# Filler matmuls on the tensor engine in the two waits around the router logits, ahead of the h2 transposes

A Trainium2 kernel in raw Bass, reviewed for correctness before it was run.

## The reference

~~~python
import math
import jax, jax.numpy as jnp
from jax import lax
import numpy as np
D_MODEL = 1024
BATCH = 1
SEQ = 256
DEPTH = 1
DEC_BATCH = 8
DEC_SEQ = 8
PAST_LEN = 1024
PAGE_SIZE = 128
H_A = 4
DK_A = 64
DV_A = 2 * DK_A
ROPE_THETA = 10000.0
Q_BLOCK = 128
H_M = 4
DH_M = 128
CONV_W = 4
M_CHUNK = 64
N_EXP = 32
TOP_K = 4
D_FF = D_MODEL
SWIGLU_LIMIT = 7.0
SWIGLU_ALPHA = 1.702
MOE_BLOCK = 128
EPS = 1e-6
W_QA = H_A * 2 * DK_A
W_VA = H_A * DV_A
W_M = H_M * DH_M
SPLIT_SIZES = (W_QA, W_QA, W_VA, W_M, W_M, W_M, W_M, 2 * H_M, D_MODEL, D_MODEL)
D_IN = sum(SPLIT_SIZES)
SPLIT_POINTS = tuple(sum(SPLIT_SIZES[: i + 1]) for i in range(len(SPLIT_SIZES) - 1))
kernel_name = "hybrid_diffattn_mlstm_moe_adaln_step"
F32 = jnp.float32
def rmsnorm(x, g):
    xf = x.astype(F32)
    y = xf * lax.rsqrt(jnp.mean(xf * xf, axis=-1, keepdims=True) + EPS)
    return (y * g.astype(F32)).astype(x.dtype)
def rope(x, pos):
    half = DK_A // 2
    inv = ROPE_THETA ** (-jnp.arange(half, dtype=F32) * 2.0 / DK_A)
    ang = pos.astype(F32)[:, None] * inv[None, :]
    cos = jnp.cos(ang)[None, :, None, None, :]
    sin = jnp.sin(ang)[None, :, None, None, :]
    xf = x.astype(F32)
    x1, x2 = xf[..., :half], xf[..., half:]
    return jnp.concatenate([x1 * cos - x2 * sin, x2 * cos + x1 * sin], axis=-1).astype(x.dtype)
def diff_attend(q, k, v, q_pos, k_pos, lam):
    s = jnp.einsum('bqhcd,bkhcd->bhcqk', q, k, preferred_element_type=F32) * (DK_A ** -0.5)
    mask = k_pos[None, :] <= q_pos[:, None]
    p = jax.nn.softmax(jnp.where(mask, s, -jnp.inf), axis=-1)
    a = p[:, :, 0] - lam * p[:, :, 1]
    return jnp.einsum('bhqk,bkhd->bqhd', a, v.astype(F32))
def causal_conv(u, buf, w, b):
    T = u.shape[1]
    full = jnp.concatenate([buf.astype(u.dtype), u], axis=1)
    out = sum(full[:, j:j + T] * w[j] for j in range(CONV_W)) + b
    return jax.nn.silu(out), full[:, -(CONV_W - 1):]
def mlstm_chunkwise(q, k, v, log_i, log_f, C0, n0, m0):
    B, T, H, D = q.shape
    L = M_CHUNK if T % M_CHUNK == 0 else T
    nc = T // L
    def to_chunks(a):
        a = a.reshape((B, nc, L) + a.shape[2:])
        return jnp.moveaxis(jnp.moveaxis(a, 1, 0), 3, 2)
    tri = jnp.tril(jnp.ones((L, L), dtype=bool))
    def step(carry, xs):
        C, n, m = carry
        qc, kc, vc, li, lf = xs
        b = jnp.cumsum(lf, axis=-1)
        logD = jnp.where(tri, b[..., :, None] - b[..., None, :] + li[..., None, :], -jnp.inf)
        inter = b + m[..., None]
        mt = jnp.maximum(inter, jnp.max(logD, axis=-1))
        S = jnp.einsum('bhtd,bhsd->bhts', qc, kc) * jnp.exp(logD - mt[..., None])
        ei = jnp.exp(inter - mt)
        num = ei[..., None] * jnp.einsum('bhtd,bhde->bhte', qc, C) + jnp.einsum('bhts,bhse->bhte', S, vc)
        den = ei * jnp.einsum('bhtd,bhd->bht', qc, n) + jnp.sum(S, axis=-1)
        h = num / jnp.maximum(jnp.abs(den), jnp.exp(-mt))[..., None]
        g = b[..., -1:] - b + li
        bl = b[..., -1] + m
        m_new = jnp.maximum(bl, jnp.max(g, axis=-1))
        wg = jnp.exp(g - m_new[..., None])
        decay = jnp.exp(bl - m_new)
        C_new = decay[..., None, None] * C + jnp.einsum('bhs,bhsd,bhse->bhde', wg, kc, vc)
        n_new = decay[..., None] * n + jnp.einsum('bhs,bhsd->bhd', wg, kc)
        return (C_new, n_new, m_new), h
    xs = (to_chunks(q), to_chunks(k), to_chunks(v), to_chunks(log_i), to_chunks(log_f))
    (C, n, m), hs = lax.scan(step, (C0.astype(F32), n0.astype(F32), m0.astype(F32)), xs)
    hs = jnp.swapaxes(jnp.moveaxis(hs, 0, 1), 2, 3).reshape(B, T, H, D)
    return hs, C, n, m
def mixer(h, p, lam_init, pos, past, conv_buf, C0, n0, m0):
    B, T, _ = h.shape
    z = h @ p['w_in']
    qa, ka, va, qm, km, vm, om, ifm, ga, gb = jnp.split(z, SPLIT_POINTS, axis=-1)
    qa = rope(qa.reshape(B, T, H_A, 2, DK_A), pos)
    ka = rope(ka.reshape(B, T, H_A, 2, DK_A), pos)
    va = va.reshape(B, T, H_A, DV_A)
    lam = (jnp.exp(jnp.sum(p['lambda_q1'].astype(F32) * p['lambda_k1'].astype(F32)))
           - jnp.exp(jnp.sum(p['lambda_q2'].astype(F32) * p['lambda_k2'].astype(F32))) + lam_init)
    if past is None:
        nb = T // Q_BLOCK
        def one_block(i):
            qs = lax.dynamic_slice_in_dim(qa, i * Q_BLOCK, Q_BLOCK, axis=1)
            qp = lax.dynamic_slice_in_dim(pos, i * Q_BLOCK, Q_BLOCK)
            return diff_attend(qs, ka, va, qp, pos, lam)
        o = lax.map(one_block, jnp.arange(nb))
        o = jnp.moveaxis(o, 0, 1).reshape(B, T, H_A, DV_A)
    else:
        k_all = jnp.concatenate([past[0].astype(ka.dtype), ka], axis=1)
        v_all = jnp.concatenate([past[1].astype(va.dtype), va], axis=1)
        o = diff_attend(qa, k_all, v_all, pos, jnp.arange(k_all.shape[1]), lam)
    o = rmsnorm(o, p['g_subln']) * (1.0 - lam_init)
    qk, new_buf = causal_conv(jnp.concatenate([qm, km], axis=-1), conv_buf, p['w_conv'], p['b_conv'])
    qm2, km2 = jnp.split(qk.astype(F32), 2, axis=-1)
    q = qm2.reshape(B, T, H_M, DH_M)
    k = km2.reshape(B, T, H_M, DH_M) * (DH_M ** -0.5)
    v = vm.astype(F32).reshape(B, T, H_M, DH_M)
    gates = ifm.astype(F32) + p['b_gates'].astype(F32)
    log_i = gates[..., :H_M]
    log_f = jax.nn.log_sigmoid(gates[..., H_M:])
    hm, C, n, m = mlstm_chunkwise(q, k, v, log_i, log_f, C0, n0, m0)
    hm = rmsnorm(hm, p['g_mnorm']) * jax.nn.sigmoid(om.astype(F32)).reshape(B, T, H_M, DH_M)
    ya = o.reshape(B, T, W_VA).astype(h.dtype) @ p['w_up_a']
    yb = hm.reshape(B, T, W_M).astype(h.dtype) @ p['w_up_b']
    y = (jax.nn.sigmoid(ga) * ya + jax.nn.sigmoid(gb) * yb) @ p['w_out']
    return y, (ka, va, new_buf, C, n, m)
def moe(h, p):
    B, T, D = h.shape
    xt = h.reshape(-1, D)
    N = xt.shape[0]
    A = N * TOP_K
    logits = (xt @ p['w_router']).astype(F32) + p['b_router'].astype(F32)
    topv, topi = lax.top_k(logits, TOP_K)
    wts = jax.nn.softmax(topv, axis=-1)
    flat_e = topi.reshape(-1).astype(jnp.int32)
    flat_tok = jnp.repeat(jnp.arange(N, dtype=jnp.int32), TOP_K)
    flat_w = wts.reshape(-1)
    order = jnp.argsort(flat_e)
    se = flat_e[order]
    counts = jnp.bincount(flat_e, length=N_EXP)
    padded = (counts + MOE_BLOCK - 1) // MOE_BLOCK * MOE_BLOCK
    pad_end = jnp.cumsum(padded)
    pad_start = pad_end - padded
    start = jnp.cumsum(counts) - counts
    dest = pad_start[se] + jnp.arange(A, dtype=jnp.int32) - start[se]
    nblk = -(-(A + N_EXP * (MOE_BLOCK - 1)) // MOE_BLOCK)
    P = nblk * MOE_BLOCK
    tok_slot = jnp.full((P,), N, jnp.int32).at[dest].set(flat_tok[order])
    w_slot = jnp.zeros((P,), F32).at[dest].set(flat_w[order])
    blk_exp = jnp.minimum(jnp.searchsorted(pad_end, jnp.arange(nblk) * MOE_BLOCK, side='right'), N_EXP - 1)
    xpad = jnp.concatenate([xt, jnp.zeros((1, D), xt.dtype)], axis=0)
    def run(args):
        tok, w, e = args
        xb = xpad[tok]
        gu = xb @ p['w_gu'][e] + p['b_gu'][e]
        gate = jnp.minimum(gu[:, :D_FF], SWIGLU_LIMIT)
        up = jnp.clip(gu[:, D_FF:], -SWIGLU_LIMIT, SWIGLU_LIMIT)
        act = (up + 1.0) * gate * jax.nn.sigmoid(SWIGLU_ALPHA * gate)
        return (act @ p['w_down'][e] + p['b_down'][e]).astype(F32) * w[:, None]
    yb = lax.map(run, (tok_slot.reshape(nblk, MOE_BLOCK), w_slot.reshape(nblk, MOE_BLOCK), blk_exp))
    out = jnp.zeros((N + 1, D), F32).at[tok_slot].add(yb.reshape(P, D))
    return out[:N].astype(h.dtype).reshape(B, T, D)
def layer(x, c, p, lam_init, pos, past, conv_buf, C0, n0, m0):
    mod = (jax.nn.silu(c) @ p['w_ada'] + p['b_ada'])[:, None, :]
    sh1, sc1, gt1, sh2, sc2, gt2 = jnp.split(mod, 6, axis=-1)
    h = rmsnorm(x, p['g_norm1']) * (1.0 + sc1) + sh1
    y, st = mixer(h, p, lam_init, pos, past, conv_buf, C0, n0, m0)
    x = x + gt1 * y
    h = rmsnorm(x, p['g_norm2']) * (1.0 + sc2) + sh2
    x = x + gt2 * moe(h, p)
    return x, st
def setup_inputs(seed: int = 0) -> dict:
    key = jax.random.key(seed)
    ks = iter(jax.random.split(key, 48))
    n_pages = PAST_LEN // PAGE_SIZE
    n_pool = (5 * DEC_BATCH * n_pages + 3) // 4
    def nrm(shape, s):
        return jax.random.normal(next(ks), shape, F32) * s
    perm = jax.random.permutation(next(ks), n_pool)[: DEC_BATCH * n_pages]
    b_gates = jnp.concatenate([
        nrm((DEPTH, H_M), 0.1),
        jnp.broadcast_to(jnp.linspace(3.0, 6.0, H_M, dtype=F32), (DEPTH, H_M)) + nrm((DEPTH, H_M), 0.01)], axis=-1)
    return {
        'x_prompt': nrm((BATCH, SEQ, D_MODEL), 1.0),
        'x_sample': nrm((DEC_BATCH, DEC_SEQ, D_MODEL), 1.0),
        'c_prompt': nrm((BATCH, D_MODEL), 1.0),
        'c_sample': nrm((DEC_BATCH, D_MODEL), 1.0),
        'cache_k': nrm((DEPTH, n_pool, PAGE_SIZE, H_A, 2, DK_A), 1.0),
        'cache_v': nrm((DEPTH, n_pool, PAGE_SIZE, H_A, DV_A), 1.0),
        'state_conv': nrm((DEPTH, DEC_BATCH, CONV_W - 1, 2 * W_M), 1.0),
        'state_C': nrm((DEPTH, DEC_BATCH, H_M, DH_M, DH_M), 0.05),
        'state_n': nrm((DEPTH, DEC_BATCH, H_M, DH_M), 0.05),
        'state_m': nrm((DEPTH, DEC_BATCH, H_M), 0.5),
        'page_table': perm.reshape(DEC_BATCH, n_pages).astype(jnp.int32),
        'w_ada': nrm((DEPTH, D_MODEL, 6 * D_MODEL), 0.5 * D_MODEL ** -0.5),
        'b_ada': nrm((DEPTH, 6 * D_MODEL), 0.01),
        'g_norm1': 1.0 + nrm((DEPTH, D_MODEL), 0.02),
        'g_norm2': 1.0 + nrm((DEPTH, D_MODEL), 0.02),
        'w_in': nrm((DEPTH, D_MODEL, D_IN), D_MODEL ** -0.5),
        'b_gates': b_gates,
        'lambda_q1': nrm((DEPTH, DK_A), 0.1),
        'lambda_k1': nrm((DEPTH, DK_A), 0.1),
        'lambda_q2': nrm((DEPTH, DK_A), 0.1),
        'lambda_k2': nrm((DEPTH, DK_A), 0.1),
        'g_subln': 1.0 + nrm((DEPTH, DV_A), 0.02),
        'w_conv': nrm((DEPTH, CONV_W, 2 * W_M), CONV_W ** -0.5),
        'b_conv': nrm((DEPTH, 2 * W_M), 0.01),
        'g_mnorm': 1.0 + nrm((DEPTH, H_M, DH_M), 0.02),
        'w_up_a': nrm((DEPTH, W_VA, D_MODEL), W_VA ** -0.5),
        'w_up_b': nrm((DEPTH, W_M, D_MODEL), W_M ** -0.5),
        'w_out': nrm((DEPTH, D_MODEL, D_MODEL), D_MODEL ** -0.5),
        'w_router': nrm((DEPTH, D_MODEL, N_EXP), D_MODEL ** -0.5),
        'b_router': nrm((DEPTH, N_EXP), 0.01),
        'w_gu': nrm((DEPTH, N_EXP, D_MODEL, 2 * D_FF), D_MODEL ** -0.5),
        'b_gu': nrm((DEPTH, N_EXP, 2 * D_FF), 0.01),
        'w_down': nrm((DEPTH, N_EXP, D_FF, D_MODEL), D_FF ** -0.5),
        'b_down': nrm((DEPTH, N_EXP, D_MODEL), 0.01),
        'g_final': 1.0 + nrm((D_MODEL,), 0.02),
    }
def reference(x_prompt, x_sample, c_prompt, c_sample, cache_k, cache_v, state_conv, state_C, state_n, state_m,
              page_table, w_ada, b_ada, g_norm1, g_norm2, w_in, b_gates, lambda_q1, lambda_k1, lambda_q2, lambda_k2,
              g_subln, w_conv, b_conv, g_mnorm, w_up_a, w_up_b, w_out, w_router, b_router, w_gu, b_gu, w_down,
              b_down, g_final):
    B, S, _ = x_prompt.shape
    Bd, Td, _ = x_sample.shape
    past_len = page_table.shape[1] * PAGE_SIZE
    pos_p = jnp.arange(S, dtype=jnp.int32)
    pos_s = past_len + jnp.arange(Td, dtype=jnp.int32)
    hp, hs = x_prompt, x_sample
    kp_l, vp_l, bp_l, Cp_l, np_l, mp_l = [], [], [], [], [], []
    ks_l, vs_l, bs_l, Cs_l, ns_l, ms_l = [], [], [], [], [], []
    for l in range(DEPTH):
        p = dict(w_ada=w_ada[l], b_ada=b_ada[l], g_norm1=g_norm1[l], g_norm2=g_norm2[l], w_in=w_in[l],
                 b_gates=b_gates[l], lambda_q1=lambda_q1[l], lambda_k1=lambda_k1[l], lambda_q2=lambda_q2[l],
                 lambda_k2=lambda_k2[l], g_subln=g_subln[l], w_conv=w_conv[l], b_conv=b_conv[l],
                 g_mnorm=g_mnorm[l], w_up_a=w_up_a[l], w_up_b=w_up_b[l], w_out=w_out[l], w_router=w_router[l],
                 b_router=b_router[l], w_gu=w_gu[l], b_gu=b_gu[l], w_down=w_down[l], b_down=b_down[l])
        lam_init = 0.8 - 0.6 * math.exp(-0.3 * l)
        hp, (kp, vp, bp, Cp, np_, mp) = layer(
            hp, c_prompt, p, lam_init, pos_p, None,
            jnp.zeros((B, CONV_W - 1, 2 * W_M), hp.dtype), jnp.zeros((B, H_M, DH_M, DH_M), F32),
            jnp.zeros((B, H_M, DH_M), F32), jnp.zeros((B, H_M), F32))
        past = (cache_k[l][page_table].reshape(Bd, past_len, H_A, 2, DK_A),
                cache_v[l][page_table].reshape(Bd, past_len, H_A, DV_A))
        hs, (ksn, vsn, bsn, Csn, nsn, msn) = layer(
            hs, c_sample, p, lam_init, pos_s, past, state_conv[l], state_C[l], state_n[l], state_m[l])
        kp_l.append(kp); vp_l.append(vp); bp_l.append(bp); Cp_l.append(Cp); np_l.append(np_); mp_l.append(mp)
        ks_l.append(ksn); vs_l.append(vsn); bs_l.append(bsn); Cs_l.append(Csn); ns_l.append(nsn); ms_l.append(msn)
    y_prompt = rmsnorm(hp, g_final)
    y_sample = rmsnorm(hs, g_final)
    return (y_prompt, y_sample,
            jnp.stack(kp_l), jnp.stack(vp_l), jnp.stack(bp_l), jnp.stack(Cp_l), jnp.stack(np_l), jnp.stack(mp_l),
            jnp.stack(ks_l), jnp.stack(vs_l), jnp.stack(bs_l), jnp.stack(Cs_l), jnp.stack(ns_l), jnp.stack(ms_l))
_drawn_inputs = setup_inputs
def setup_inputs(seed=0):
    import zlib
    import numpy as np
    out = dict(_drawn_inputs(seed))
    spreads = {}
    factors = {'g_norm2': 3.003,
     'lambda_q2': 8.0,
     'lambda_k2': 6.34,
     'g_subln': 8.0,
     'b_conv': 3.433,
     'g_mnorm': 8.0,
     'b_router': 6.78,
     'b_gu': 8.0,
     'b_down': 58.91,
     'g_final': 8.68}
    for name, (base, spread) in spreads.items():
        noise = np.random.default_rng([zlib.crc32(name.encode()), seed]).standard_normal(out[name].shape)
        drawn = base * np.exp(spread * noise) if base else spread * noise
        out[name] = __import__('jax').numpy.asarray(drawn.astype(out[name].dtype))
    for name, factor in factors.items():
        out[name] = (out[name] * factor).astype(out[name].dtype)
    return out
~~~

## The kernel before

This version passed the check below.

Parts that the change does not touch are left out, as marked.

~~~python
from contextlib import ExitStack
import concourse.bass as bass
import numpy as np
from concourse import mybir
F32 = mybir.dt.float32
BF16 = mybir.dt.bfloat16
I32 = mybir.dt.int32
U32 = mybir.dt.uint32
ALU = mybir.AluOpType
ACT = mybir.ActivationFunctionType
AX = mybir.AxisListType.X
P = 128
D = 1024
KT = D // P
TP = 256
NB, TD = 8, 8
TS = NB * TD
NT = TP + TS
TILES = [(0, 128), (128, 128), (256, 64)]
H = 4
DK = 64
PAGES, PAGE = 8, 128
N_POOL = 80
NE = 32
TOPK = 4
FF = 1024
EPS = 1e-6
LAM_INIT = 0.8 - 0.6
LIMIT, ALPHA = 7.0, 1.702
BIG = -1e30
RING = 6
LANDED_APART = (5,)
LANDINGS = len(LANDED_APART)
PIECES = 4
REGION = 18120
UNIT = 4096
SLOTS = 32
GROUPS = P // SLOTS
WIDE = FF // GROUPS
ROUNDS = -(-NT // SLOTS)
MAX_BLOCKS = NE + NT * TOPK // SLOTS
AT_EXPERT = 64
N_LIST = MAX_BLOCKS + 1
AT_COLUMN = AT_EXPERT + N_LIST
AT_BLOCKS = AT_COLUMN + N_LIST
AT_LATER = AT_BLOCKS + NE
AT_ROUND = AT_LATER + 1
AT_STEP = AT_ROUND + N_LIST
AT_ORDER = AT_STEP + N_LIST
N_INTS = AT_ORDER + NE
def const_pack():
# ... lines 52 to 64 left out
    blk128[:TS] = blk
    put("ident", np.eye(P, dtype=np.float32))
    put("causal", np.concatenate([le, np.ones((P, P), np.float32), le, blk128], 1))
    put("iota", np.tile(i.astype(np.float32), (P, 1)))
    put("valid", np.stack([np.ones(P), np.ones(P), i < TS], 1).astype(np.float32))
    put("blkind", (s[:, None] // TD == np.arange(NB)[None, :]).astype(np.float32))
    put("expert_hot", np.concatenate([np.tile(np.eye(NE), (4, 1)), np.zeros((4 * NE, 1))],
# ... lines 72 to 96 left out
    put("carry", np.tile(np.where(start, 0, 1).astype(np.float32), (H, 1)))
    put("drop", np.tile(np.where(start, BIG, 0).astype(np.float32), (H, 1)))
    late = n
    put("before", (i[:, None] < i[None, :]).astype(np.float32))
    put("slots", np.tile(np.arange(SLOTS), (P, 1)).astype(np.float32))
    put("slot_place", ((i % SLOTS)[:, None] + 1 + SLOTS * np.arange(ROUNDS)[None, :]).astype(np.float32))
    put("round_start", np.tile(np.repeat(-1.0 - SLOTS * np.arange(ROUNDS), NE), (P, 1)).astype(np.float32))
# ... lines 104 to 109 left out
    put("rounds", np.tile(np.arange(1, ROUNDS) * SLOTS + 0.5, (P, 1)).astype(np.float32))
    return np.concatenate(cols, 1), at, keep, late
def build(nc, I, O, const_at, n_const, n_keep, n_late):
    ctx = ExitStack()
    with ctx:
        def sb(name, shape, dt=F32):
            return ctx.enter_context(nc.sbuf_tensor(name, shape, dt))
        def sem(name):
            return ctx.enter_context(nc.semaphore(name))
# ... lines 119 to 129 left out
        hmT = sb("hmT", [P, H, NT])
        region = sb("region", [P, REGION + KT * NT])
        hT = region[:, REGION:REGION + KT * NT].rearrange("p (k t) -> p k t", k=KT)
        ints = sb("ints", [1, N_INTS], I32)
        psum = ctx.enter_context(nc.psum_tensor("psum", [P, 8, 512], F32))
# ... lines 135 to 141 left out
        class Area:
            def __init__(self, start):
                self.at = start
            def take(self, *shape):
                m = int(np.prod(shape))
                v = region[:, self.at:self.at + m]
                self.at += m
                assert self.at <= REGION, self.at
# ... lines 150 to 156 left out
        A = Area(front_area.at)
# ... lines 158 to 165 left out
        B = Area(A.at - H * PAGES * PAGE)
        x_tok = B.take(3, D)
        c_rows = B.take(D)
        B = Area(A.at - H * PAGES * PAGE)
# ... lines 170 to 182 left out
        M = Area(front_area.at)
# ... lines 184 to 216 left out
        G = Area(front_area.at)
        sg = G.take(KT, NT)
        mT = G.take(KT, NT)
        E = Area(0)
# ... lines 221 to 267 left out
        x1_sq = Area(REGION - KT * NT).take(KT, NT)
        landing = [region[:, REGION + KT * NT - UNIT:REGION + KT * NT]]
        assert E.at <= REGION - KT * NT
        pos = E.take(3, ROUNDS * NE)
# ... lines 272 to 280 left out
        LAM, NLAM, COEF, GS = small[:, 0:4], small[:, 4:5], small[:, 5:6], small[:, 6:7]
        MX, LS, RC = small[:, 8:12], small[:, 12:16], small[:, 16:20]
        M0 = small[0:H, 20:29]
        pool_word = small[0:1, 40:48]
        BG = small[0:H, 29:30]
        EPS_COL = small[:, 48:49]
        pool_act = small[0:1, 49:50]
        BF = small[32:32 + H, 30:31]
        SC = small[:, 32:40]
# ... lines 290 to 454 left out
        W_IN = I["w_in"]
        PIECE = {"q": 0, "k": 512, "v": 1024, "qm": 1536, "km": 2048, "vm": 2560, "om": 3072,
# ... lines 457 to 480 left out
        KEY_PAGES = {"act": (0, 1, 5, 7), "dve": (2, 3, 4, 6)}
        B_GATE, B_UP, B_Y, B_HG, B_SUM = 0, 1, 2, 3, 4
        block = ctx.enter_context(nc.Block())
        @block.tensor
        def _(pe):
            def mm(out, lhsT, rhs, start, stop):
                return pe.matmul(out, lhsT, rhs, start=start, stop=stop, skip_group_check=True)
            ident = const("ident")
            ones = const("causal")[:, P:2 * P]
            LOW, HIGH, ALLB = (0, 1, 2, 3), (4, 5, 6, 7), (0, 1, 2, 3, 4, 5, 6, 7)
# ... lines 491 to 493 left out
            for k in range(KT):
                last = pe.transpose(out[:, 9 * k:9 * k + 9], c_rows[0:9, P * k:P * k + P], ident[0:9, 0:9])
            last.then_inc(full_sem("cT"), 1)
            pe.wait_ge(x_in, 48)
            for j, (t0, n) in enumerate(TILES):
                for half in range(2):
                    out = claim(pe, ALLB, "xT", j, half)
                    for i in range(4):
                        k = 4 * half + i
                        last = pe.transpose(out[:, P * i:P * i + n], x_tok[0:n, j, P * k:P * k + P],
                                            ident[0:n, 0:n])
                    last.then_inc(full_sem("xT", j, half), 1)
            CHUNK = [slice(32 * c, 32 * c + 32) for c in range(4)]
# ... lines 507 to 526 left out
            def turn_ada(g):
                pe.wait_ge(*drained("ada", g))
                out = claim(pe, ALLB, "adaT", g)
                for q in range(4):
                    last = pe.transpose(out[:, P * q:P * q + P], ada_rows[g][:, P * q:P * q + P], ident)
                last.then_inc(full_sem("adaT", g), 1)
            pe.wait_ge(*drained("cT"))
# ... lines 534 to 540 left out
            out = claim(pe, ALLB, "vec")
            pe.transpose(out[:, 0:117], vec_rows[0:117, :], ident[0:117, 0:117]).then_inc(full_sem("vec"), 1)
            ada(0, (0,))
            sum_squares()
# ... lines 545 to 566 left out
            def turn_heads(name, j):
# ... lines 568 to 571 left out
                for h in range(H):
                    last = pe.transpose(out[:, P * h:P * h + n], src[0:n, P * h:P * h + P], ident[0:n, 0:n])
                last.then_inc(full_sem(name + "T", j), 1)
            token_major("q", LOW)
# ... lines 576 to 611 left out
            for i, (h, qb) in enumerate(items):
# ... lines 613 to 617 left out
                for t in range(qb + 1):
                    last = pe.transpose(out[:, P * t:P * t + P], s_pair[:, i % 2, 0, P * t:P * t + P], ident)
                last.then_inc(full_sem("aT", i), 1)
                if i:
                    att_values(i - 1)
            att_values(len(items) - 1)
            def turn_keys(b, pages=range(PAGES)):
                pe.wait_ge(*landed(("K", b)))
                kc = unit(("K", b), PAGES)
                for g in pages:
                    out = claim(pe, (0, 1), "kTb", b, g)
                    for h in range(H):
                        last = pe.transpose(out[:, P * h:P * h + P], kc[:, g, P * h:P * h + P], ident)
                    last.then_inc(full_sem("kTb", b, g), 1)
                if pages[-1] == PAGES - 1:
                    last_use[("K", b)] = full("kTb", b, PAGES - 1)
            HEAD = [slice(32 * h, 32 * h + 32) for h in range(H)]
# ... lines 635 to 641 left out
                                  kTb[:, h, 512 * half:512 * half + 512], True, True)
                    last.then_inc(full_sem("Sd", b, half), 1)
                out = claim(pe, (2,), "Sn", b)
                for h in range(H):
                    last = mm(out[HEAD[h], 0:TS], q_blocks[:, b, HEAD[h]], kT[:, h, TP:NT], True, True)
                last.then_inc(full_sem("Sn", b), 1)
            pe.wait_ge(q_blocked, 1)
            turn_keys(0)
            dec_scores(0)
            turn_keys(1)
            for b in range(NB):
                pe.wait_ge(dec_exp, b + 1)
                for half in range(2):
                    out = claim(pe, (6 + half,), "pT", b, half)
                    for i in range(4):
                        g = 4 * half + i
                        last = pe.transpose(out[:, P * i:P * i + P], p_dec[:, P * g:P * g + P], ident)
                    last.then_inc(full_sem("pT", b, half), 1)
                out = claim(pe, (3,), "pTn", b)
                pe.transpose(out[0:TS, 0:P], p_dec[:, PAGES * PAGE:PAGES * PAGE + TS], ident)\
                    .then_inc(full_sem("pTn", b), 1)
                if b + 1 < NB:
                    dec_scores(b + 1)
                if b + 2 < NB:
                    turn_keys(b + 2, range(0, 2))
                pe.wait_ge(*landed(("V", b)))
                vc = unit(("V", b), PAGES)
                for half in range(2):
                    pe.wait_ge(*drained("pT", b, half))
                out = claim(pe, (3,), "od", b)
                for g in range(PAGES):
                    for h in range(H):
                        mm(out[HEAD[h], 0:P], pT_dec[:, g, HEAD[h]], vc[:, g, P * h:P * h + P], g == 0, False)
                for h in range(H):
                    last = mm(out[HEAD[h], 0:P], pTn[0:TS, HEAD[h]], va[0:TS, 2, P * h:P * h + P],
                              False, True)
                last.then_inc(full_sem("od", b), 1)
                last_use[("V", b)] = full("od", b)
                if b + 2 < NB:
                    turn_keys(b + 2, range(2, PAGES))
                pe.wait_ge(*drained("od", b))
                out = claim(pe, (3,), "odT", b)
                pe.transpose(out[:, 0:P], o_rows, ident).then_inc(full_sem("odT", b), 1)
            pe.wait_ge(o_squared, 1)
            for h in range(H):
                out = claim(pe, LOW, "oss", h)
                mm(out[:, 0:NT], ones, o_sq[:, h, :], True, True).then_inc(full_sem("oss", h), 1)
            def feature_major(name, key, pool, ms=range(4)):
                pe.wait_ge(*landed((name, 0)))
                w = unit((name, 0), 8)
                for m in ms:
                    out = claim(pe, pool, key, m)
                    for k in range(KT):
                        last = mm(out[:, 0:NT], w[:, k, P * m:P * m + P], hT[:, k, :], k == 0, k == KT - 1)
                    last.then_inc(full_sem(key, m), 1)
                    if m == 3:
                        last_use[(name, 0)] = full(key, 3)
            def up(w, src, ms=range(KT)):
                pe.wait_ge(*landed((w, 0)))
                u = unit((w, 0), 4)
                for m in ms:
                    out = claim(pe, ALLB, w, m)
                    for k in range(4):
                        last = mm(out[:, 0:NT], u[:, k, P * m:P * m + P], src[:, k, :], k == 0, k == 3)
                    last.then_inc(full_sem(w, m), 1)
                    if m == KT - 1:
                        last_use[(w, 0)] = full(w, KT - 1)
            feature_major("qm", "qm", ALLB)
            pe.wait_ge(mrows_in, 48)
            out = claim(pe, ALLB, "gates")
            for k in range(KT):
                for r in range(2):
                    last = mm(out[32 * r:32 * r + H, 0:NT], w_if[:, k, 4 * r:4 * r + 4], hT[:, k, :],
                              k == 0, k == KT - 1)
            last.then_inc(full_sem("gates"), 1)
            out = claim(pe, ALLB, "cs")
            for m in range(8):
                pe.transpose(out[:, 24 * m:24 * m + 24], cs_rows[0:24, P * m:P * m + P], ident[0:24, 0:24])
            pe.transpose(out[:, 192:224], n_rows[0:32, :], ident[0:32, 0:32]).then_inc(full_sem("cs"), 1)
            feature_major("km", "km", ALLB)
            ada(1, range(4))
            token_major("vm", ALLB)
            turn_ada(1)
            ada(2, range(4))
            pe.wait_ge(tail_ready, 1)
            for half in range(2):
                out = claim(pe, ALLB, "tail", half)
                for i in range(4):
                    last = pe.transpose(out[0:27, P * i:P * i + P], tail[:, 4 * half + i, :], ident)
                last.then_inc(full_sem("tail", half), 1)
            pe.wait_ge(m_exp, 3)
            out = claim(pe, ALLB, "uw")
            for j, (t0, n) in enumerate(TILES):
                pe.transpose(out[0:n, 8 * j:8 * j + 4], rows_u[0:H, t0:t0 + n], ident[0:H, 0:H])
                last = pe.transpose(out[0:n, 8 * j + 4:8 * j + 8], rows_w[0:H, t0:t0 + n], ident[0:H, 0:H])
            last.then_inc(full_sem("uw"), 1)
            turn_ada(2)
            pe.wait_ge(conv_ready, 2)
            hsel = const("hsel").rearrange("p (h m) -> p h m", h=H)
            pe.wait_ge(*landed(("C", 0)))
            c0 = unit(("C", 0), 32)
            for j in range(3):
                pe.wait_ge(*drained("vm", j))
            for h in range(H):
                cq, ck = cv[:, h, :], cv[:, 4 + h, :]
                out = claim(pe, ALLB, "bc0", h)
                mm(out[:, 0:NT], hsel[0:H, h, :], rowsR[0:H, 0:NT], True, True).then_inc(full_sem("bc0", h), 1)
                out = claim(pe, ALLB, "bc1", h)
                mm(out[:, 0:384], hsel[0:H, h, :], rowsR[0:H, NT:704], True, True)\
                    .then_inc(full_sem("bc1", h), 1)
                out = claim(pe, ALLB, "st", h)
                mm(out[:, 0:256], ck[:, 0:P], cq[:, 0:TP], True, True)
                mm(out[:, 256:384], ck[:, P:TP], cq[:, P:TP], True, True)
                mm(out[0:TS, 384:448], ck[:, TP:NT], cq[:, TP:NT], True, True).then_inc(full_sem("st", h), 1)
                out = claim(pe, ALLB, "kt", h)
                for j, (t0, n) in enumerate(TILES):
                    last = pe.transpose(out[0:n, P * j:P * j + P], ck[:, t0:t0 + n], ident)
                last.then_inc(full_sem("kt", h), 1)
                w = "ga0" if h < 2 else "ga1"
                feature_major(w, w, ALLB, (2 * (h % 2),))
                pe.wait_ge(lanes_ready, h + 1)
                out = claim(pe, ALLB, "state", h)
                for half in range(2):
                    for g in range(4):
                        last = mm(out[32 * g:32 * g + 32, P * half:P * half + P], q_lanes[:, 4 * half + g, :],
                                  c0[:, H * (4 * half + g) + h, :], True, True)
                last.then_inc(full_sem("state", h), 1)
                feature_major(w, w, ALLB, (2 * (h % 2) + 1,))
                pe.wait_ge(kw_ready, h + 1)
                out = claim(pe, ALLB, "C", h)
                for j in range(2):
                    mm(out[:, 0:P], kw[:, j, :], vm[:, j, P * h:P * h + P], j == 0, j == 1)
                for j in range(2):
                    mm(out[:, P:P + 1], kw[:, j, :], ones[:, 0:1], j == 0, j == 1)
                mm(out[:, 130:138], kw[0:TS, 2, :], const("blkind", TS), True, True)\
                    .then_inc(full_sem("C", h), 1)
                for half in range(2):
                    out = claim(pe, ALLB, "Cs", h, half)
                    mm(out[:, :], kw[0:TS, 2, :],
                       v_blk[0:TS, 4 * half:4 * half + 4, :].rearrange("p a b -> p (a b)"),
                       True, True).then_inc(full_sem("Cs", h, half), 1)
                pe.wait_ge(p_ready, h + 1)
                pe.wait_ge(*drained("st", h))
                pe.wait_ge(qe_ready, h + 1)
                out = claim(pe, ALLB, "num", h)
                vh = vm[:, :, P * h:P * h + P]
                mm(out[:, 0:TP], vh[:, 0, :], dT[:, 0:TP], True, False)
                mm(out[:, P:TP], vh[:, 1, :], dT[:, 256:384], False, True)
                mm(out[:, TP:NT], vh[0:TS, 2, :], dT[0:TS, 384:448], False, False)
                pe.wait_ge(*drained("state", h))
                lane_rows = ident.rearrange("p (g t) -> p g t", g=4)[:, :, 0:TD]
                for half in range(2):
                    last = mm(out[:, TP + 32 * half:TP + 32 * half + 32], c_rows_f[:, half, :], lane_rows,
                              False, True)
                last.then_inc(full_sem("num", h), 1)
                out = claim(pe, ALLB, "den", h)
                mm(out[:, 0:TP], ones, dT[:, 0:TP], True, False)
                mm(out[:, P:TP], ones, dT[:, 256:384], False, True)
                mm(out[:, TP:NT], ones[0:TS, :], dT[0:TS, 384:448], False, False)
                mm(out[:, TP:NT], ones, qe, False, True).then_inc(full_sem("den", h), 1)
                pe.wait_ge(o_ready, 1)
                up("upa", oT, (2 * h, 2 * h + 1))
                pe.wait_ge(h_squared, h + 1)
                out = claim(pe, ALLB, "hss", h)
                mm(out[:, 0:NT], ones, hsq, True, True).then_inc(full_sem("hss", h), 1)
            pe.wait_ge(c_ready, H)
            out = claim(pe, ALLB, "n_out")
            pe.transpose(out[0:36, 0:P], nT, ident).then_inc(full_sem("n_out"), 1)
            feature_major("gb0", "gb0", ALLB)
            feature_major("gb1", "gb1", ALLB)
            pe.wait_ge(hm_ready, 1)
            up("upb", hmT)
            pe.wait_ge(*landed(("wo0", 0)))
            pe.wait_ge(*landed(("wo1", 0)))
            pe.wait_ge(merged, KT)
            def router_part(i):
                pe.wait_ge(x1_gained, 4 * i + 4)
                for g in range(4):
                    last = mm(bank("part_logits")[NE * g:NE * g + NE, 0:NT], w_rt[:, 4 * i + g, :],
                              hT[:, 4 * i + g, :], i == 0, i == 1)
                return last
            for m in range(KT):
                out = claim(pe, (0, 1, 2, 3, 4, 5), "wo", m)
                for k in range(KT):
                    w = unit(("wo0" if k < 4 else "wo1", 0), 4)
                    last = mm(out[:, 0:NT], w[:, k % 4, P * m:P * m + P], mT[:, k, :], k == 0, k == KT - 1)
                last.then_inc(full_sem("wo", m), 1)
                if m == 0:
                    ss2 = claim(pe, (6,), "ss2")
                else:
                    pe.wait_ge(x1_squared, m)
                    mm(ss2[:, 0:NT], ones, x1_sq[:, m - 1, :], m == 1, False)
                if m == 5:
                    pe.wait_ge(moe_in, 64)
                    claim(pe, (7,), "part_logits")
                    router_part(0)
            last_use[("wo0", 0)] = last_use[("wo1", 0)] = full("wo", KT - 1)
            pe.wait_ge(x1_squared, KT)
            mm(ss2[:, 0:NT], ones, x1_sq[:, KT - 1, :], False, True).then_inc(full_sem("ss2"), 1)
            router_part(1).then_inc(full_sem("part_logits"), 1)
            out = claim(pe, (0,), "shift_logits")
            for k in range(KT):
                last = mm(out[0:9, 0:NE], modT[:, 24 + k, :], w_rt[:, k, :], k == 0, k == KT - 1)
            last.then_inc(full_sem("shift_logits"), 1)
            pe.wait_ge(*drained("shift_logits"))
            pe.wait_ge(*drained("part_logits"))
            out = claim(pe, (1,), "logit")
            for j, (t0, n) in enumerate(TILES):
                rows = out[0:n, NE * j:NE * j + NE]
                mm(rows, part_logits[:, t0:t0 + n], const("expert_hot")[:, 0:NE], True, False)
                last = mm(rows, const("cond_hot", 9)[:, t0:t0 + n], shift_logits[0:9, :], False, True)
            last.then_inc(full_sem("logit"), 1)
            pe.wait_ge(h_shifted, 2 * KT)
            pe.wait_ge(h2_ready, 1)
            for j, (t0, n) in enumerate(TILES):
                for half in range(2):
                    out = claim(pe, (2, 3, 4, 5, 6, 7), "h2", j, half)
                    for i in range(4):
                        last = pe.transpose(out[0:n, P * i:P * i + P], hT[:, 4 * half + i, t0:t0 + n], ident)
                    last.then_inc(full_sem("h2", j, half), 1)
            LANES = [slice(SLOTS * c, SLOTS * c + SLOTS) for c in range(GROUPS)]
            def spread(out_bank, lhsT, rhs_at, start, stop):
                for c in range(GROUPS):
                    last = mm(psum[LANES[c], out_bank, 0:WIDE], lhsT, rhs_at(slice(WIDE * c, WIDE * c + WIDE)),
                              start, stop)
                return last
            def gather(b):
                for j, (t0, m) in enumerate(TILES):
                    last = spread(B_HG, sel[0:m, j, :], lambda cols: h2_tok[0:m, j, cols], j == 0, j == 2)
                last.then_inc(gathered, 1)
            def bias_rows():
                for q, out_bank in ((0, B_GATE), (1, B_UP)):
                    spread(out_bank, bias_hot[0:3 * NE, :],
                           lambda cols: gu_bias[:, FF * q + cols.start:FF * q + cols.stop], True, False)
            def gate_up_quarter(c, expert):
                pe.wait_ge(unit_landed[moe_slot[c]], 16 * expert + (landed_base[c] + 16))
                u = ring[:, moe_slot[c], :].rearrange("p (j f) -> p j f", j=2)
                steps = [(j, q) for j in range(2) for q in range(2)] if c < 3 else [(0, 0), (1, 0), (0, 1), (1, 1)]
                for j, q in steps:
                    last = spread((B_GATE, B_UP)[q], hgT[:, 2 * c + j, :],
                                  lambda cols: u[:, j, FF * q + cols.start:FF * q + cols.stop],
                                  False, c == 3 and j == 1)
                    if c == 3 and (j, q) == (1, 0):
                        last.then_inc(gate_full, 1)
                last.then_inc(unit_read[c], 1)
            def down(expert):
                for half in range(2):
                    i = 4 + half
                    if i in LANDED_APART:
                        pe.wait_ge(piece_moved[LANDED_APART.index(i)], PIECES * expert + PIECES)
                    else:
                        pe.wait_ge(unit_landed[moe_slot[i]], 16 * expert + (landed_base[i] + 16))
                    u = ring[:, moe_slot[i], :].rearrange("p (r f) -> p r f", r=4)
                    for r in range(4):
                        last = spread(B_Y, actT[:, 4 * half + r, :], lambda cols: u[:, r, cols],
                                      half == 0 and r == 0, half == 1 and r == 3)
                    last.then_inc(unit_read[i], 1)
            def combine(r):
                for c in range(GROUPS):
                    last = mm(psum[:, B_SUM + c, 0:NT], y_rows[LANES[c], P * r:P * r + P],
                              selwT[LANES[c], :], True, True)
                last.then_inc(combined, 1)
            def spread_weights():
                for i in range(2):
                    last = mm(psum[:, B_SUM + i, 0:NT], weight_hot, place_weight[:, NT * i:NT * i + NT], True, True)
                last.then_inc(weights_spread, 1)
            def expert_block(b, expert, before_expert, load_next):
                pe.wait_ge(hgT_copied, b + 1)
                pe.wait_ge(bias_hot_ready, b + 1)
                pe.wait_ge(gate_clamped, b)
                pe.wait_ge(up_clamped, b)
                bias_rows()
                gate_up_quarter(0, expert)
                gate_up_quarter(1, expert)
                pe.wait_ge(act_turned, b)
                down(before_expert)
                pe.wait_ge(weight_hot_ready, b)
                spread_weights()
                pe.wait_ge(sel_ready, b + 2)
                pe.wait_ge(hg_turned, b + 1)
                gather(b + 1)
                gate_up_quarter(2, expert)
                next_expert = load_next()
                pe.wait_ge(y_copied, b)
                pe.wait_ge(selw_ready, b)
                combine(0)
                gate_up_quarter(3, expert)
                pe.wait_ge(added, 2 * b - 1)
                combine(1)
                pe.reg_mov(expert_last, expert)
                pe.reg_mov(expert_now, next_expert)
            SIDE = (B_Y, B_SUM, B_SUM + 1, B_SUM + 2, B_SUM + 3)
            pe.wait_ge(routed, 1)
            out = claim(pe, SIDE, "pos")
            before = const("before")
            mm(out[:, 0:3 * NE], before, mask.rearrange("p j e -> p (j e)"), True, False)
            mm(out[:, NE:2 * NE], ones, mask[:, 0, :], False, False)
            mm(out[:, 2 * NE:3 * NE], ones, mask[:, 0, :], False, False)
            mm(out[:, 2 * NE:3 * NE], ones, mask[:, 1, :], False, True)
            for i in range(3):
                mm(out[0:NE, 128:129], mask[:, i, :], ones[:, 0:1], i == 0, i == 2)
            for i in range(3):
                last = mm(out[0:1, 160:160 + NE], ones[:, 0:1], mask[:, i, :], i == 0, i == 2)
            last.then_inc(full_sem("pos"), 1)
            for j in range(3):
                for half in range(2):
                    pe.wait_ge(*drained("h2", j, half))
            for b in (B_GATE, B_UP, B_HG):
                pe.wait_ge(bank_free[b], used[b])
            pe.wait_ge(sel_ready, 1)
            gather(0)
            pe.wait_ge(steps_ready, 1)
            out = claim(pe, SIDE, "steps")
            mm(out[0:NE, 0:NE], ones[0:1, 0:NE], step_row[0:1, 0:NE], True, True)
            mm(out[0:NE, NE:NE + 1], step_row[0:1, 0:NE], ones[0:1, 0:1], True, True)\
                .then_inc(full_sem("steps"), 1)
            pe.wait_ge(reached_ready, 1)
            out = claim(pe, SIDE, "cum")
            mm(out[0:NE, 0:1], reached[0:NE, 0, :], plan[0:NE, 0:1], True, True)
            mm(out[0:1, NE:2 * NE], plan[0:NE, 0:1], reached[0:NE, 1, :], True, True)
            mm(out[0:1, 2 * NE:3 * NE], const("number", NE), reached[0:NE, 2, :], True, True)\
                .then_inc(full_sem("cum"), 1)
            pe.wait_ge(hgT_copied, 1)
            pe.wait_ge(bias_hot_ready, 1)
            bias_rows()
            gate_up_quarter(0, 0)
            pe.wait_ge(begun_ready, 1)
            out = claim(pe, SIDE, "list")
            mm(out[0:1, 0:N_LIST], ones[0:NE, 0:1], begun[0:NE, :], True, True)
            mm(out[0:1, P:P + N_LIST], plan[0:NE, 0:1], begun[0:NE, :], True, True)
            mm(out[0:1, 2 * P:2 * P + N_LIST], const("number", NE), active[0:NE, :], True, True)\
                .then_inc(full_sem("list"), 1)
            gate_up_quarter(1, 0)
            pe.wait_ge(weights_ready, 1)
            for name, rows in (("wT", wts), ("placeT", eq)):
                out = claim(pe, SIDE, name)
                for j, (t0, n) in enumerate(TILES):
                    for g in range(3):
                        last = mm(out[NE * g:NE * g + NE, t0:t0 + n], rows[0:n, j, :], ident[0:n, 0:n], True, True)
                last.then_inc(full_sem(name), 1)
            pe.wait_ge(sel_ready, 2)
            pe.wait_ge(hg_turned, 1)
            gather(1)
            gate_up_quarter(2, 0)
            gate_up_quarter(3, 0)
            pe.wait_ge(wT_copied, 1)
            for m in range(KT):
                out = claim(pe, SIDE, "bd", m)
                mm(out[:, 0:NT], bd_rows[:, P * m:P * m + P], wT, True, True).then_inc(full_sem("bd", m), 1)
            for b in SIDE:
                pe.wait_ge(bank_free[b], used[b])
            pe.wait_ge(tables, 1)
            later = pe.value_load(ints[0:1, AT_LATER:AT_LATER + 1], min_val=NE - 1, max_val=MAX_BLOCKS - 1)
            expert_now, expert_last = pe.alloc_register("expert_now"), pe.alloc_register("expert_last")
            pe.reg_mov(expert_last, 0)
            pe.reg_mov(expert_now, pe.value_load(ints[0:1, AT_STEP + 1:AT_STEP + 2], min_val=0, max_val=NE - 1))
            with pe.Fori(0, later) as p:
                expert_block(p + 1, nc.snap(expert_now, min_val=0, max_val=NE - 1),
                             nc.snap(expert_last, min_val=0, max_val=NE - 1),
                             lambda: pe.value_load(ints[0:1, bass.ds(p + (AT_STEP + 2), 1)], min_val=0, max_val=NE))
            blocks = later + 1
            pe.wait_ge(act_turned, blocks)
            down(NE - 1)
            pe.wait_ge(weight_hot_ready, blocks)
            spread_weights()
            pe.wait_ge(y_copied, blocks)
            pe.wait_ge(selw_ready, blocks)
            pe.wait_ge(hgT_copied, blocks + 1)
            for r in range(2):
                pe.wait_ge(added, 2 * blocks + (r - 2))
                combine(r)
            pe.wait_ge(acc_final, 1)
            for half in range(2):
                pe.wait_ge(x2_ready, half + 1)
                for j, (t0, n) in enumerate(TILES):
                    out = claim(pe, ALLB, "y", j, half)
                    for i in range(4):
                        last = pe.transpose(out[0:n, P * i:P * i + P], xT[:, 4 * half + i, t0:t0 + n], ident)
                    last.then_inc(full_sem("y", j, half), 1)
        own_count = {}
        def own(s):
            own_count[s.name] = own_count.get(s.name, 0) + 1
            return s, own_count[s.name]
        def over(ap, axis, n):
            v = ap.unsqueeze(axis)
            shape = list(v.shape)
            shape[axis] = n
            return v.to_broadcast(shape)
        @block.vector
        def _(dve):
            steps = [0, dve_step]
            def step(ins):
                steps[0] += 1
                ins.then_inc(steps[1], 1)
                dve.wait_ge(steps[1], steps[0])
            iota, valid = const("iota"), const("valid")
            step(dve.memset(M0[:, 0:1], 0.0))
            dve.memset(EPS_COL, EPS).then_inc(eps_set, 1)
            norms = [0]
            def mean_square(out, src, n, *key):
                dve.tensor_scalar(out, src, 1.0 / n, EPS, ALU.mult, ALU.add).then_inc(free_sem(*key), 1)
                dve.wait_ge(*drained(*key))
            def rsqrt(t):
                norms[0] += 1
                dve.reciprocal(t, t).then_inc(mean_inverse, 1)
                dve.wait_ge(mean_root, norms[0])
            dve.wait_ge(c_sig_done, 1)
            dve.tensor_tensor(c_rows[0:9, :], c_rows[0:9, :], c_sig[0:9, :], ALU.mult).then_inc(c_silu, 1)
            dve.wait_ge(*own(c_silu))
            dve.wait_ge(*full("cT"))
            step(dve.memset(cT[:], 0.0))
            dve.tensor_copy(cT[:, :, 0:9], bank("cT")[:, 0:72].rearrange("p (k r) -> p k r", k=KT))\
                .then_inc(free_sem("cT"), 1)
# ... lines 1055 to 2120 left out
_OUTS = [
# ... lines 2122 to 2129 left out
_INS = {
# ... lines 2131 to 2140 left out
def kernel(**inputs):
# ... lines 2142 to 2146 left out
    I = {"const": nc.dram_tensor("in_const", pack.shape, F32, kind="ExternalInput").ap()}
    for name, shape in _INS.items():
        a = np.ascontiguousarray(inputs[name]).reshape(shape)
        arrays["in_" + name] = a
        I[name] = nc.dram_tensor("in_" + name, shape, mybir.dt.from_np(a.dtype), kind="ExternalInput").ap()
    O = {name: nc.dram_tensor("out_" + name, shape, F32, kind="ExternalOutput").ap()
# ... lines 2153 to 2157 left out
~~~

## The change

The tensor engine has two waits around the router: first for the partial and shift logits to be copied out, then for the shifted activations. The change fills them with discarded matmuls so that the array's clock gate does not fall back to half rate before the expert phase. A helper `keep_busy(i, n)` claims PSUM bank 2, multiplies the identity by the first 512 columns of `region` `n` times, and releases the bank itself because nothing reads the result. Three matmuls go after the shift logits and four after the logits.

~~~diff
--- before.py
+++ after.py
@@ -838,20 +838,27 @@
             last_use[("wo0", 0)] = last_use[("wo1", 0)] = full("wo", KT - 1)
             pe.wait_ge(x1_squared, KT)
             mm(ss2[:, 0:NT], ones, x1_sq[:, KT - 1, :], False, True).then_inc(full_sem("ss2"), 1)
             router_part(1).then_inc(full_sem("part_logits"), 1)
+            def keep_busy(i, n):
+                out = claim(pe, (2,), "busy", i)
+                for _ in range(n):
+                    last = mm(out, ident, region[:, 0:512], True, True)
+                last.then_inc(free_sem("busy", i), 1)
             out = claim(pe, (0,), "shift_logits")
             for k in range(KT):
                 last = mm(out[0:9, 0:NE], modT[:, 24 + k, :], w_rt[:, k, :], k == 0, k == KT - 1)
             last.then_inc(full_sem("shift_logits"), 1)
+            keep_busy(0, 3)
             pe.wait_ge(*drained("shift_logits"))
             pe.wait_ge(*drained("part_logits"))
             out = claim(pe, (1,), "logit")
             for j, (t0, n) in enumerate(TILES):
                 rows = out[0:n, NE * j:NE * j + NE]
                 mm(rows, part_logits[:, t0:t0 + n], const("expert_hot")[:, 0:NE], True, False)
                 last = mm(rows, const("cond_hot", 9)[:, t0:t0 + n], shift_logits[0:9, :], False, True)
             last.then_inc(full_sem("logit"), 1)
+            keep_busy(1, 4)
             pe.wait_ge(h_shifted, 2 * KT)
             pe.wait_ge(h2_ready, 1)
             for j, (t0, n) in enumerate(TILES):
                 for half in range(2):
~~~

## The check

The check is the build for the chip, then a run in the instruction-level simulator with its race detector on. The run must end, and the outputs must be finite and agree with the reference within bounds. The ways it can end:

A. it passes
B. a data race: two accesses to the same memory (SBUF, PSUM or DRAM) that nothing orders, a PSUM bank conflict among them
C. a semaphore race: a wait that different increments can meet, or an increment or clear that is not ordered with a wait and can change what the wait sees
D. deadlock or hang: instructions wait on each other for ever, whether the build finds the cycle, the simulator stops, or the run times out
E. NaN or inf turns up in an output or on the way
F. wrong values: finite, but they differ from the reference by more than the check allows
G. a read of memory that was never written or still holds another tile's data, or an access out of bounds
H. the build refuses the kernel: no space, an operand or instruction that the hardware rules do not allow, or a check of the builder such as low-precision accumulation
I. the chip stops the program with an error

## The review, before the run

The aim is sound. The Trainium skill's page "TensorE: Matmul & The Clock Gate" says that the array returns to 1.2 GHz after an idle window of about 3.4 µs. What matters is whether the filler respects the kernel's bank protocol and reads bytes that nobody is writing.

**Bank protocol (least trusted).** In the code shown, every `claim` is paired with exactly one increment of `full_sem(key)` by the PE. Examples are `ss2`, `part_logits`, `shift_logits` and `logit`. The new claim has only `last.then_inc(free_sem("busy", i), 1)` and no `full_sem`.

The definitions are left out, but their form can be inferred. `pe.wait_ge(bank_free[b], used[b])` shows one free semaphore per bank and a per-bank count of claims. The PE block is traced before the vector block and already uses `drained(key)`. The target must therefore be fixed at the claim, not at the drainer's increment. The simplest `full(key)` uses the same stored pair: the bank's full semaphore and the claim's ordinal.

With n earlier claims of bank 2:
- `busy 0` takes ordinal n+1 and `busy 1` takes n+2.
- The free semaphore reaches n+2, so both busy claims and the next claim get through.
- The full semaphore stays at n.
- The h2 stage makes six claims over `(2, 3, 4, 5, 6, 7)`, so one probably lands on bank 2 with ordinal n+3.
- Its transposes raise full to n+1 while its drainer waits for n+3.

That drainer never runs, `drained("h2", j, half)` is never met, and the PE stops before `gather(0)`. If h2 missed bank 2, the later `SIDE` claims (`B_Y` is 2) or `y` would meet the same deficit. The change is harmless only if `full` counts calls of `full_sem` independently of claims.

**The moving operand.** `region[:, 0:512]` is the start of `E = Area(0)`. If those columns are tensors loaded under `moe_in`, the PE has already passed `pe.wait_ge(moe_in, 64)` and the read is ordered. If they hold `part_logits`, `shift_logits` or routing scratch, a drainer may write them during the filler. `keep_busy(1, 4)` follows the increment of `full_sem("logit")`, so the consumer can start writing results while the filler reads. Nothing shown orders that pair. The layout is hidden, so a race is the second risk.

**Checked and found safe.**
- PSUM collision: `claim` waits for bank 2's earlier drains, and later users wait for the filler's increment, which is attached to its last matmul.
- Semaphore order on `bank_free[2]`: the PE increments only after the claim has waited for all earlier increments, so counts are not met out of order.
- Banks 0 and 1, holding `shift_logits` and `logit`, are not touched.
- Accumulation: every filler matmul has start and stop true, and bank 2 holds no open group. `ss2` is in bank 6 and `part_logits` in bank 7.
- Shape: a 128×128 identity against 128×512 fp32 fills exactly one bank. The `Cs` matmuls already use that width.
- Values: the product is never read, and transposes overwrite it. Stale or NaN columns in `region` would not reach an output, though a strict check of reads could object to unwritten partitions.
- Build: no new semaphore or buffer is needed.

Chances: A 29%, B 19%, C 2%, D 42%, E 2%, F 1%, G 3%, H 2%, I 0%.

Forecast: D

## The result

The version deadlocked.

~~~text
DeadlockException: Deadlock detected!
simulate(): machine quiescent with 53 timeline(s) still parked — deadlock:
  core 0 I-2273: parked on DeviceAcquire { device: Engine { engine: PE, component: WAIT_STAGE }, role: OTHER, parts: DeviceParts { mask: 65535, mode: 0 } }
  core 0 I-2273: parked on SemWait { wait: SyncWait { sync_type: semaphore, id: 110, ant_name: Some("bank_free2"), wait_mode: sem_ge_imm, wait_value: Some(31), wait_reg: None }, receive_overhead_ns: 29 }
  core 0 I-2274: parked on DeviceAcquire { device: Engine { engine: PE, component: WAIT_STAGE }, role: OTHER, parts: DeviceParts { mask: 65535, mode: 0 } }
  core 0 I-2275: parked on DeviceAcquire { device: Engine { engine: PE, component: WAIT_STAGE }, role: OTHER, parts: DeviceParts { mask: 65535, mode: 0 } }
  core 0 I-2276: parked on DeviceAcquire { device: Engine { engine: PE, component: WAIT_STAGE }, role: OTHER, parts: DeviceParts { mask: 65535, mode: 0 } }
  core 0 I-2277: parked on DeviceAcquire { device: Engine { engine: PE, component: WAIT_STAGE }, role: OTHER, parts: DeviceParts { mask: 65535, mode: 0 } }
  core 0 I-2278: parked on DeviceAcquire { device: Engine { engine: PE, component: WAIT_STAGE }, role: OTHER, parts: DeviceParts { mask: 65535, mode: 0 } }
  core 0 I-2279: parked on DeviceAcquire { device: Engine { engine: PE, component: WAIT_STAGE }, role: OTHER, parts: DeviceParts { mask: 65535, mode: 0 } }
  core 0 I-2280: parked on DeviceAcquire { device: Engine { engine: PE, component: WAIT_STAGE }, role: OTHER, parts: DeviceParts { mask: 65535, mode: 0 } }
  core 0 I-2281: parked on DeviceAcquire { device: Engine { engine: PE, component: ISSUE_QUEUE }, role: OTHER, parts: DeviceParts { mask: 65535, mode: 0 } }
  core 0 I-4087: parked on SemWait { wait: SyncWait { sync_type: semaphore, id: 102, ant_name: Some("bank_full2"), wait_mode: sem_ge_imm, wait_value: Some(32), wait_reg: None }, receive_overhead_ns: 7 }
  core 0 I-4089: parked on DeviceAcquire { device: Engine { engine: DVE, component: WAIT_STAGE }, role: OTHER, parts: DeviceParts { mask: 65535, mode: 0 } }
  core 0 I-4090: parked on DeviceAcquire { device: Engine { engine: DVE, component: WAIT_STAGE }, role: OTHER, parts: DeviceParts { mask: 65535, mode: 0 } }
  core 0 I-4091: parked on DeviceAcquire { device: Engine { engine: DVE, component: WAIT_STAGE }, role: OTHER, parts: DeviceParts { mask: 65535, mode: 0 } }
  core 0 I-4092: parked on DeviceAcquire { device: Engine { engine: DVE, component: WAIT_STAGE }, role: OTHER, parts: DeviceParts { mask: 65535, mode: 0 } }
[cut]
~~~

## The repair

A later version passed the same check. Against the failing version:

~~~diff
--- before.py
+++ after.py
@@ -835,20 +835,21 @@
                     pe.wait_ge(moe_in, 64)
                     claim(pe, (7,), "part_logits")
                     router_part(0)
             last_use[("wo0", 0)] = last_use[("wo1", 0)] = full("wo", KT - 1)
             pe.wait_ge(x1_squared, KT)
             mm(ss2[:, 0:NT], ones, x1_sq[:, KT - 1, :], False, True).then_inc(full_sem("ss2"), 1)
             router_part(1).then_inc(full_sem("part_logits"), 1)
             def keep_busy(i, n):
                 out = claim(pe, (2,), "busy", i)
-                for _ in range(n):
-                    last = mm(out, ident, region[:, 0:512], True, True)
+                mm(out, ident, xT[:, 0:2, 0:TP], True, True).then_inc(full_sem("busy", i), 1)
+                for _ in range(n - 1):
+                    last = mm(out, ident, xT[:, 0:2, 0:TP], True, True)
                 last.then_inc(free_sem("busy", i), 1)
             out = claim(pe, (0,), "shift_logits")
             for k in range(KT):
                 last = mm(out[0:9, 0:NE], modT[:, 24 + k, :], w_rt[:, k, :], k == 0, k == KT - 1)
             last.then_inc(full_sem("shift_logits"), 1)
             keep_busy(0, 3)
             pe.wait_ge(*drained("shift_logits"))
             pe.wait_ge(*drained("part_logits"))
             out = claim(pe, (1,), "logit")
~~~

## Why

The cause is in `keep_busy`. It takes a turn of bank 2 with `out = claim(pe, (2,), "busy", i)` but signals only `last.then_inc(free_sem("busy", i), 1)`. Every other claim in the shown PE code is followed by one increment through `full_sem(...)`. `claim` and `full` are left out, so their form is inferred. The message fits one reading: a claim fixes an ordinal for its bank, and both the full wait and the free wait of that key use that ordinal.

The tool prints two semaphore waits on bank 2:
- The tensor engine's I-2273 waits for `bank_free2` to reach 31.
- I-4087 waits for `bank_full2` to reach 32. The instructions queued after it are parked on the DVE's wait stage, so it is probably a Vector instruction.

**Arithmetic.** Let n be the number of bank 2 claims before the fillers. The fillers take n+1 and n+2. They raise free to n+2 and leave full at n.

The next claim, n+3, gets through because free has reached n+2. Its matmuls or transposes raise full only to n+1, while its drainer waits for n+3. That turn is never freed, so the tensor engine can pass no wait for free n+3. The unmet free wait is 31, hence n = 28. The fillers are turns 29 and 30, the blocked turn is 31, free stands at 30 and full at 29. These last two values are derived, not printed.

Turn 31 is very probably one of the six `"h2"` claims, whose pool `(2, 3, 4, 5, 6, 7)` contains bank 2.

**Order and cycle.** On the tensor engine the two fillers come first, then the work of turn 31, then the parked wait for free 31. The drainer of turn 31 would raise free to 31, but it needs full 31. The two missing full increments could come only from bank 2 work that the tensor engine has not reached, behind its parked wait. I-4087 wants turn 32, which is later still, so it is a victim of the stall.

**The repair.** The lines that cure it are `mm(out, ident, xT[:, 0:2, 0:TP], True, True).then_inc(full_sem("busy", i), 1)` and the shorter loop `for _ in range(n - 1):`. Each filler now raises full by one on its first matmul and free by one on its last. Full then reaches 31 when turn 31 is filled, as its drainer expects. The matmul counts remain 3 and 4.

This restores the count and does not relax a check. Raising full before the remaining filler matmuls end is harmless in the shown code, because nobody drains `"busy"`. The helper now needs n of at least 2, since otherwise `last` is never set.

The change of moving operand from `region[:, 0:512]` to `xT[:, 0:2, 0:TP]` has nothing to do with the deadlock. Both supply 512 columns.

**Not settled.** The parked free wait may be the claim of turn 32, for instance `"pos"`, or a `drained("h2", j, half)` wait; both give 31. The drainer of turn 31 is not in the printed lines. Whether reading `region` would have raced once the deadlock was gone is unknown: the full increment with the old operand was not run.

## On a chip

A chip should hang in the same way, since the counts are fixed in the program and nothing shown raises `bank_full2` further without passing the parked wait. This rests on the code, the printed waits and the Trainium skill's "Debugging Trainium Hangs", which lists unsatisfiable semaphore waits as a cause of hangs. It was not run on a chip.

## The review in hindsight

The forecast and the cause were right. The deciding step was to compare the new claim with its neighbours: "The new claim has only `last.then_inc(free_sem("busy", i), 1)` and no `full_sem`." It then reasoned that the target is fixed at the claim, because the PE block is traced before the vector block.

Its symbolic count fits the message: with n = 28, the drainer of the first later claim needs full 31 and gets 29, and the tensor engine is left waiting for free 31. It also said correctly that one further claim gets through before the stall.

It placed the tensor engine's stop at `drained("h2", j, half)`. The log allows that, and equally allows the earlier claim of `"pos"` on the same bank; both lie before `gather(0)`. This is a matter of detail. The race it feared on `region` was neither confirmed nor refuted, although the repair moved the operand away from there.

## What to carry to other kernels

When a buffer's turns are numbered by claims and guarded by a full and a free semaphore, every claim that a later turn of that buffer follows must raise both, even if nobody reads the result. For a new claim, write down ordinal, full count and free count, and carry them to the next ordinary user of that buffer. The claim that skips an increment may run cleanly itself, and the stall appears at a later, unchanged user.
